# A change to a kernel

A Trainium2 kernel in Tile. Each change is traced through the code before it is run; then its result is given, and at the end why.

## The inputs

From the reference program:

~~~python
D_MODEL = 1024
BATCH = 1
SEQ = 512
DEPTH = 2
HEAD_DIM = 64
ROPE_DIM = HEAD_DIM // 4
ROPE_THETA = 500000.0
Q_BLOCK = 128
LN_EPS = 1e-5
DIFF_HEADS = 4
NSA_HEADS = 8
NSA_KV_HEADS = 2
NSA_CMP_LEN = 32
NSA_CMP_STRIDE = 16
NSA_CMP_HIDDEN = 256
NSA_SEL_LEN = 64
NSA_TOPK = 8
NSA_WINDOW = 512
NSA_Q_BLOCK = 64
NSA_N_BRANCH = 3
NSA_BIG = 1e4
NEG = -1e30
FOX_HEADS = D_MODEL // HEAD_DIM
FOX_WIDTH = FOX_HEADS * HEAD_DIM
D_FF = 4 * D_MODEL
ALPHA = (2 * DEPTH) ** 0.25
BETA = (8 * DEPTH) ** -0.25
N_EVEN = (DEPTH + 1) // 2
N_ODD = DEPTH // 2
DIFF_QK = DIFF_HEADS * 2 * HEAD_DIM
DIFF_V = DIFF_HEADS * 2 * HEAD_DIM
NSA_Q = NSA_HEADS * HEAD_DIM
NSA_KV = NSA_KV_HEADS * HEAD_DIM
EVEN_SPLITS = (DIFF_QK, DIFF_QK, DIFF_V, NSA_Q, NSA_KV, NSA_KV, NSA_KV, NSA_KV, NSA_KV, NSA_KV, NSA_HEADS * NSA_N_BRANCH)
EVEN_COLS = sum(EVEN_SPLITS)
EVEN_MIX = DIFF_V + NSA_Q
ODD_SPLITS = (FOX_WIDTH, FOX_WIDTH, FOX_WIDTH, FOX_HEADS)
ODD_COLS = sum(ODD_SPLITS)
DEPTH_2 = 1
def setup_inputs(seed=0):
    out = dict(first_inputs(seed))
    for name, value in second_inputs(seed + 1).items():
        if name != "x":
            out[name + "_2"] = value
    return out
def setup_inputs(seed=0):
    import zlib
    import numpy as np
    out = dict(_drawn_inputs(seed))
    spreads = {}
    factors = {'diff_subln': 23.651,
     'nsa_pe': 30.325,
     'nsa_cmp_b1': 56.516,
     'ctx_2': 8.0,
     'c_ctx_2': 8.0,
     'b_ada_2': 4.245,
     'ssd_conv_b_2': 8.0,
     'ssd_dt_bias_2': 3.251,
     'ssd_d_2': 35.161,
     'ssd_norm_w_2': 4.602,
     'pool_scale_2': 8.0,
     'ln1_b_2': 2.776,
     'ffn_conv_b_2': 8.0,
     'ln2_b_2': 2.852,
     'nsa_cmp_w1': 2.95}
    for name, (base, spread) in spreads.items():
        noise = np.random.default_rng([zlib.crc32(name.encode()), seed]).standard_normal(out[name].shape)
        drawn = base * np.exp(spread * noise) if base else spread * noise
        out[name] = __import__('jax').numpy.asarray(drawn.astype(out[name].dtype))
    for name, factor in factors.items():
        out[name] = (out[name] * factor).astype(out[name].dtype)
    return out
~~~

## The kernel

This version passes the check below. Parts that the changes do not touch are left out, as marked.

~~~python
import itertools
import math
from contextlib import ExitStack
import numpy as np
import concourse.bass as bass
import concourse.bacc as bacc
import concourse.tile as tile
from concourse import mybir
from concourse.bass_utils import run_bass_kernel_spmd
F32 = mybir.dt.float32
F32R = mybir.dt.float32r
BF16 = mybir.dt.bfloat16
AF = mybir.ActivationFunctionType
OP = mybir.AluOpType
AX = mybir.AxisListType
PSUM = bass.MemoryType.PSUM
DRAM = bass.MemoryType.DRAM
S = 512
D = 1024
T = 4
KT = 8
WT = 1024
ALPHA = 4.0 ** 0.25
# ... lines 24 to 60 left out
    half = 8
# ... lines 62 to 65 left out
        cs = np.ones((rows, len(pos)), f)
# ... lines 67 to 71 left out
    cs, sn = rope(np.arange(S), 128)
# ... lines 73 to 75 left out
    cs, sn = rope(16 * n + 31, 128)
# ... lines 77 to 83 left out
def _prepare(x):
    i = {k: np.asarray(v) for k, v in x.items()}
    a = {}
    xs = i["x"][0]
# ... lines 88 to 91 left out
    qa, ka, va, qn, kc, vc, ksl, vsl, kw, vw, g = (w[:, o[j]:o[j + 1]] for j in range(11))
# ... lines 93 to 103 left out
    q, k, v, fl = w[:, :1024], w[:, 1024:2048], w[:, 2048:3072], w[:, 3072:]
# ... lines 105 to 109 left out
    up = i["ffn_w_up_2"][0]
# ... lines 111 to 140 left out
    a["lng"] = i["ln_gain"].reshape(4, D)
    a["lnb"] = i["ln_bias"].reshape(4, D)
    a.update({"c_" + k: v for k, v in _constants().items()})
    return {k: np.ascontiguousarray(v) for k, v in a.items()}
ALL = slice(None)
class Cat:
    def __init__(self, a, b):
# ... lines 148 to 160 stand in the diff
        ps = ctx.enter_context(pool("ps", 2, PSUM))
        def bank(tag):
            return ps.tile([128, 512], F32, name=tag, tag=tag, bufs=2)
        def load_const(name, shape=None):
            src = I["c_" + name]
            t = const.tile(list(shape or src.shape), F32, name=name)
            SY.dma_start(t, src)
            return t
        def dump(name, ap):
            if name in dbg:
                SY.dma_start(dbg[name], ap)
# ... lines 172 to 176 left out
        def weight(name, j, n=1024, held=None):
            raw = wp.tile([128, WT], F32, name="wraw", bufs=WB[0])
            SY.dma_start(raw[:, :n], I[name][j])
            if held:
                hi = held[0].tile([128, WT], F32R, name="rhi", bufs=held[1])
                lo = held[0].tile([128, WT], F32R, name="rlo", bufs=held[1])
            else:
                hi = wp.tile([128, WT], F32R, name="whi", bufs=WB[1])
                lo = wp.tile([128, WT], F32R, name="wlo", bufs=WB[1])
            A.activation(hi[:, :n], raw[:, :n], AF.Copy)
            wsub[0].tensor_sub(lo[:, :n], raw[:, :n], f(hi[:, :n]))
            return hi, lo
        def mm3(o, wh, wl, xh, xl, start, stop):
            PE.matmul(o, wh, xh, start=start, stop=False)
            PE.matmul(o, wh, xl, start=False, stop=False)
            PE.matmul(o, wl, xh, start=False, stop=stop)
# ... lines 193 to 199 left out
        def proj(name, j, xh, xl, n=S, o=None):
# ... lines 201 to 225 left out
        xpool = ctx.enter_context(pool("xT"))
        dram = ctx.enter_context(pool("dram", 1, DRAM))
        ypool = ctx.enter_context(pool("y"))
        def new_x():
            return (xpool.tile([128, KT, S], F32R, name="xh"), xpool.tile([128, KT, S], F32R, name="xl"))
        xh, xl = new_x()
        ready = {4: weight("w0a", 4)}
        with pool("xraw", 4) as xr:
            for k in range(0, KT, 2):
                r = xr.tile([128, 2, S], F32, name="xraw")
                SY.dma_start(r, I["xT"][:, k:k + 2])
                A.activation(xh[:, k:k + 2], r, AF.Copy)
                V.tensor_sub(xl[:, k:k + 2], r, f(xh[:, k:k + 2]))
        mask = load_const("mask")
        ones = const.tile([128, 128], F32, name="ones")
        V.memset(ones, 1.0)
        epst = const.tile([128, 3], F32, name="epst")
# ... lines 243 to 251 stand in the diff
            V.reciprocal(z, z)
            V.tensor_mul(z, z, e)
            V.tensor_mul(e, z, z)
            V.tensor_scalar(dst, e, 1.0 / 17, None, op0=OP.mult)
            for k in range(7, 0, -1):
                V.scalar_tensor_tensor(dst, dst, 1.0 / (2 * k + 1), e, op0=OP.add, op1=OP.mult)
            V.scalar_tensor_tensor(dst, dst, 1.0, z, op0=OP.add, op1=OP.mult)
            V.tensor_scalar(z, y, 0.0, None, op0=OP.max)
            V.scalar_tensor_tensor(dst, dst, 2.0, z, op0=OP.mult, op1=OP.add)
        def rows(src_ap, n, off=0):
# ... lines 262 to 265 left out
            r = small.tile([128, 2], F32, name="rs")
# ... lines 267 to 273 left out
        HALVES = (slice(0, 512), slice(512, 1024))
        def norm(p, dst, y, s, eps, g, b, tag="z", direct=1):
# ... lines 276 to 308 left out
        def transpose_in(src, h, l, t, nk=KT, banks=("acc", "T")):
            for b in range(0, nk, 4):
                pt = bank(banks[b // 4])
                for k in range(4):
                    PE.transpose(pt[:, 128 * k:128 * k + 128], src[:, 128 * (b + k):128 * (b + k) + 128], ident)
                v = pt.rearrange("p (a c) -> p a c", a=4)
                ts = slice(128 * t, 128 * t + 128)
                dh, dl = (h[b // 4][:, :, ts], l[b // 4][:, :, ts]) if isinstance(h, list) else (h[:, b:b + 4, ts], l[:, b:b + 4, ts])
                A.activation(dh, v, AF.Copy)
                V.tensor_sub(dl, v, f(dh))
        def out_proj(name, nk, lh, ll, y, last, first=0):
            bk = [bank("S"), bank("S"), bank("T"), bank("T")]
            for c in range(nk // 2):
                wh, wl = weight(name, first + c)
                for t in range(T):
                    for kk in range(2):
                        k = 2 * c + kk
                        ts = slice(t * 128, t * 128 + 128)
                        ws = slice(kk * 512, kk * 512 + 512)
                        mm3(bk[t], lh[:, k, ts], ll[:, k, ts], wh[:, ws], wl[:, ws], k == 0, k == nk - 1)
            return bk
        def tokens_last(p, name, first, nk, lh, ll, done, held=None):
            w = [weight(name, first + c, held=(p, held or nk // 2)) for c in range(nk // 2)]
            for t in range(T):
                o = bank("o")
                ts = slice(t * 128, t * 128 + 128)
                for k in range(nk):
                    wh, wl = w[k // 2]
# ... lines 337 to 352 stand in the diff
            transpose_in(z, x2[0], x2[1], t)
        def ln_rows(p, g, b, tag="ln"):
            gt = p.tile([128, D], F32, name=tag + "g")
            bt = p.tile([128, D], F32, name=tag + "b")
# ... lines 357 to 392 stand in the diff
                    o = early[j] if c == 0 and j < 2 else proj(up, c * CH + j, xh, xl)
                    r = p.tile([128, S], F32, name="relu", bufs=2)
                    q = p.tile([128, S], F32, name="sqr", bufs=2)
                    A.activation(r, o, AF.Relu)
                    G.tensor_tensor(q, r, r, op=OP.mult)
                    A.activation(hh[:, j], r, AF.Square)
                    V.tensor_sub(hl[:, j], q, f(hh[:, j]))
                return hh, hl
            def add(c, t, half, o):
                ys = y[:, t, 512 * half:512 * half + 512]
# ... lines 403 to 406 left out
            for c in range(nc_):
                nh = up_chunk(c + 1) if c < nc_ - 1 else None
                if c == nc_ - 1:
                    finish()
                    gt, bt = ln_rows(p, g, b)
                    after = after(bt)
                    st = [sums2() for t in range(T)]
                    x2 = new_x()
                    def done(t, os_):
                        for half in range(2):
# ... lines 417 to 423 stand in the diff
                    bk = [bank(n) for n in order[turn % 3]]
                    turn += 1
                    for cc in range(CH // 2):
                        tick()
                        wh, wl = weight(dn, first + cc)
                        for t in range(T):
                            for kk in range(2):
                                k = 2 * cc + kk
                                ts = slice(t * 128, t * 128 + 128)
                                ws = slice(kk * 512, kk * 512 + 512)
# ... lines 434 to 438 left out
        def stack_q(at, h, l, tag="QS"):
            q = at.tile([128, 2, S], F32R, name=tag)
            SY.dma_start(f(q[0:64, 0]), f(h[0:64]))
            SY.dma_start(f(q[64:128, 0]), f(l[0:64]))
            SY.dma_start(f(q[0:64, 1]), f(h[64:128]))
            SY.dma_start(f(q[64:128, 1]), f(l[64:128]))
            return q
        def stack_k(k, src):
            for i in range(2):
# ... lines 448 to 454 stand in the diff
            score(s[:, :n], slice(128 * t, 128 * t + 128), n)
            m = small.tile([128, 1], F32, name="m", bufs=6)
            l = small.tile([128, 1], F32, name="l", bufs=6)
            P = at.tile([128, 256 if t < 2 else S], F32, name="Ps" if t < 2 else "P", bufs=pb[0])
            V.tensor_tensor_reduce(out=P[:, :n], in0=s[:, :n], in1=mask[:, 384 - 128 * t:512], op0=OP.add, op1=OP.min,
                                   scale=1.0, scalar=3e38, accum_out=m)
            A.activation(P[:, :n], P[:, :n], AF.Exp, bias=m, scale=-1.0, accum_out=l)
# ... lines 462 to 464 left out
            return at.tile([128, 1664], F32R, name="ph", bufs=pb[1]), at.tile([128, 1664], F32R, name="pl", bufs=pb[1])
# ... lines 466 to 476 left out
        def map_pt(at, score, r=None):
# ... lines 478 to 493 left out
            c = at.tile([128, S], F32, name="rx")
# ... lines 495 to 498 left out
        def weighted(o, i, v, ph, pl, kb, start, stop=False):
# ... lines 500 to 544 left out
        def conv_silu2(p, o, n, j, cw, bufs=2):
# ... lines 546 to 557 left out
        def hilo(h, l, src, scale=None):
            if scale is None:
                A.activation(h, src, AF.Copy)
                V.tensor_sub(l, src, f(h))
            else:
                A.activation(h, src, AF.Copy, scale=scale)
                V.scalar_tensor_tensor(l, src, scale, f(h), op0=OP.mult, op1=OP.subtract)
        def to_tokens(dst, tiles, nt, n):
            for t in range(nt):
# ... lines 567 to 569 left out
                dst(t, pt[:, :n])
        def decays(p, dtr, nt, tri):
# ... lines 572 to 578 stand in the diff
            n = nt * 16
            dav = R["dA"].rearrange("p a b -> p (a b)")
            for i, m in enumerate(("U", "L", "ones")):
                PE.matmul(o[:, 64 * i:64 * i + n], tri[m], dav, start=True, stop=True)
            R["cs"] = p.tile(sh, F32, name="cs")
            R["tot"] = p.tile(sh, F32, name="tot")
            ov = o[:, 0:192].rearrange("p (i a b) -> p i a b", i=3, b=16)
            V.tensor_copy(R["cs"][:, :, 0:8], ov[:, 0, 0:nt, 0:8])
            V.tensor_copy(R["cs"][:, :, 8:16], ov[:, 1, 0:nt, 8:16])
# ... lines 588 to 640 left out
        def ctx_states(p, slots, c):
# ... lines 642 to 647 left out
                st = small.tile([128, 2, 6], F32, name="st", bufs=8)
# ... lines 649 to 670 left out
            dtr = p.tile([128, 2, 16], F32, name="dtr")
# ... lines 672 to 691 left out
            for i, (a, b) in enumerate(((0, 1), (1, 0))):
                state_step(slots, states[0], R, a, 0, X, B[:, 0], B[:, 1], i == 0)
                yield 1
                state_step(slots, states[1], R, b, 1, X, B[:, 0], B[:, 1], i == 0)
                yield 1
        HP = 100000
        def weave(gens):
            order = sorted(((k + 0.5) / n, i) for i, (g, n) in enumerate(gens) for k in range(n))
# ... lines 700 to 721 stand in the diff
            A.activation(lams[:, 0:2], lams[:, 0:2], AF.Exp)
            V.tensor_sub(lams[:, 2:3], lams[:, 1:2], lams[:, 0:1])
            nlam = lams[:, 3:4]
            V.tensor_scalar(nlam, lams[:, 2:3], -LAM_INIT, None, op0=OP.add)
            sg = sb.tile([128, 1], F32, name="sg")
            SY.dma_start(sg, I["subln"])
            V.tensor_scalar(sg, sg, 1.0 - LAM_INIT, None, op0=OP.mult)
            KCS = sb.tile([128, 2, 32], F32R, name="KCS")
            KCL = sb.tile([128, 2, 32], F32R, name="KCL")
            VCJ = sb.tile([64, 2, 2, 128], F32R, name="VCJ")
# ... lines 732 to 746 stand in the diff
                    w = bass.AP(tensor=w.tensor, offset=w.offset, ap=[w.ap[0], [2, 16], [16, 31]])
                    V.tensor_tensor(ab[:, :, g, 0:31], w, pe[:, j, :, None].to_broadcast([128, 16, 31]), op=OP.add)
                parts = []
# ... lines 750 to 757 stand in the diff
                for c in range(4):
                    wh, wl = weight("cw1", j * 4 + c)
                    for kk in range(4):
                        jj = c * 4 + kk
                        ws = slice(kk * 256, kk * 256 + 256)
                        abh, abl = parts[jj // 8]
# ... lines 764 to 779 stand in the diff
                yield 1
                w2h, w2l = weight("cw2", j, 128)
                o2 = bank("acc")
                for c in range(2):
                    ws = slice(c * 64, c * 64 + 64)
                    if j == 0:
                        mm3(o2[0:64, 0:64], w2h[:, ws], w2l[:, ws], hth[:, c], htl[:, c], c == 0, c == 1)
# ... lines 787 to 795 stand in the diff
                    V.tensor_add(kx, kx, ksw)
                    kx3 = kx.rearrange("p (a b) -> p a b", a=2)
# ... lines 798 to 811 left out
            def gated_values():
                bk = [bank("acc"), bank("acc"), bank("o"), bank("o")]
                proj_tokens("w0g", 0, 2, 280, xh, xl, bk)
                for t in range(T):
                    src = bk[t][:, 0:256].rearrange("p (a b) -> p a b", a=4)
                    A.activation(VSW[:, t, :, 0:64], src, AF.Copy)
                    A.activation(GT[:, t], bk[t][:, 256:280], AF.Exp, scale=-1.0)
                    V.tensor_sub(VSW[:, t, :, 64:128], src, f(VSW[:, t, :, 0:64]))
                V.tensor_scalar(GT, GT, 1.0, None, op0=OP.add)
# ... lines 821 to 827 stand in the diff
                    PE.transpose(pt[:, 128 * t:128 * t + 128], v[:, 128 * t:128 * t + 128], ident)
                vh = at.tile([128, S], F32R, name="vh", bufs=1)
                vl = at.tile([128, S], F32R, name="vl", bufs=1)
# ... lines 831 to 838 stand in the diff
                e.tensor_tensor(sh, sh, C["sink"], op=OP.mult)
                e.tensor_tensor(xs, xs, C["cosk"], op=OP.mult)
# ... lines 841 to 850 stand in the diff
            LOV = "d3 g0".split()
# ... lines 852 to 860 stand in the diff
            def diff_score(h, i):
                r = slice(64 * i, 64 * i + 64)
                qh, ql, kh, kl = (x[r] for x in unit["d", h])
                def score(o, ts, n):
                    mm3(o, qh[:, ts], ql[:, ts], kh[:, 0:n], kl[:, 0:n], True, True)
                return score
            def diff_attend(h):
                ph, pl = pt = new_pt(at)
# ... lines 869 to 882 left out
                sq = at.tile([128, S], F32, name="sq", tag="fin", bufs=1)
# ... lines 884 to 886 left out
                for t in range(T):
                    PE.matmul(ss[:, t:t + 1], sq[:, 128 * t:128 * t + 128], ones[:, 0:1], start=True, stop=True)
                V.tensor_scalar(r[:, 0], ss[:, 0:T], 1.0 / 128, 1e-5, op0=OP.mult, op1=OP.add)
                G.tensor_tensor(r[:, 1], r[:, 0], epst[:, 2:3].to_broadcast([128, T]), op=OP.pow)
                rt = bank("T")
# ... lines 892 to 907 stand in the diff
                s = bank("S")
                for t in range(T):
                    for i in range(2):
                        c = (t * 2 + i) * 32
                        ts = slice(128 * t, 128 * t + 128)
                        PE.matmul(s[:, c:c + 32], q[:, i, ts], KCS[:, g], start=True, stop=False)
                        PE.matmul(s[:, c:c + 32], q[:, i, ts], KCL[:, g], start=False, stop=True)
                e = at.tile([128, T, 2, 32], F32, name="ce", bufs=1)
# ... lines 916 to 922 left out
                A.activation(e, e, AF.Exp, scale=-1.0)
# ... lines 924 to 926 left out
                G.tensor_tensor(e, e, vk, op=OP.mult)
                G.tensor_tensor(e, e, m[:, :, :, None].to_broadcast([128, T, 2, 32]), op=OP.mult)
# ... lines 929 to 940 stand in the diff
                res[:] = pt = new_pt(at)
                for t in range(T):
                    P, l = softmax_row(at, stacked(q, i, *kv[b], p // 2), t)
                    n = 128 * (t + 1)
                    (G if p in POOLN else V).tensor_scalar(P[:, :n], P[:, :n], l, GT[:, t, 3 * h + 1 + b:3 * h + 2 + b], op0=OP.mult, op1=OP.mult)
                    transpose_row(pt, P, t)
                    yield 1
            def nsa_weighted(p, b, o, pt):
                v = VSW[:, :, 2 * b + p // 2]
                for kb in range(T):
                    c = slice(128 * kb, 512)
                    first, last = b == 0 and kb == 0, b == 1 and kb == T - 1
                    if first:
                        PE.matmul(o[:, c], v[:, kb], pt_slice(pt[0], kb), start=True, stop=False)
                    PE.matmul(o[0:64, c], v[:, kb, 0:64], pt_slice(pt[1], kb), start=False, stop=False)
                    if not first:
# ... lines 957 to 962 stand in the diff
                    nsa_weighted(p, 0, o, pt)
                    yield from nsa_rows(p, i, 1, pt)
# ... lines 965 to 978 stand in the diff
            def step(fn, *a):
                fn(*a)
# ... lines 981 to 1001 stand in the diff
            bg.append(ada_rows(L.enter_context(pool("adap"))))
            xh, xl = mlp(p, 0, y, xh, xl, I["lng"][1], I["lnb"][1], lambda b: lambda src, q, x2, t: transpose_in(src, x2[0], x2[1], t))
            dump("y", y)
# ... lines 1005 to 1016 stand in the diff
                d = v.rearrange("p (a b) (z c) -> p a b z c", b=2, c=64)
                for i in range(2):
                    A.activation(d[:, :, i, i], src[:, :, i], AF.Copy)
                    V.tensor_sub(d[:, :, i, 1 - i], src[:, :, i], f(d[:, :, i, i]))
            early = proj_split("w1a", (0, 1), xh, xl)
            v0 = sb.tile([128, T, 4, 128], F32R, name="v0")
            bk = [bank("o"), bank("o"), bank("T"), bank("T")]
# ... lines 1024 to 1030 left out
                c = at.tile([128, S], F32, name="rx")
# ... lines 1032 to 1045 left out
                    h = at.tile([128, S], F32R, name="hi2")
                    l = at.tile([128, S], F32R, name="lo2")
# ... lines 1048 to 1064 left out
            def fox_attend(p):
                augment(p, *pairs[p])
                q, k, q2, k2 = pairs[p]
                for i in range(2):
# ... lines 1069 to 1071 left out
                    ph, pl = pt = new_pt(at)
                    for t in range(T):
                        P, l = softmax_row(at, score, t)
                        n = 128 * (t + 1)
                        (G if f"A{p}" in ONP1 else V).tensor_scalar(P[:, :n], P[:, :n], l, None, op0=OP.mult)
                        transpose_row(pt, P, t)
                        yield 1
                    o = bank("o")
                    for kb in range(T):
                        v = vt[2 * p + i][:, kb]
# ... lines 1082 to 1140 stand in the diff
            def slots(i, shape, dt, name):
                return p.tile(shape, dt, name=name, tag=("rhi", "rlo")[i], bufs=4)
            def last(b):
                sc, sh = ln_rows(p, ada[1], ada[0], "ada")
# ... lines 1145 to 1154 stand in the diff
            for t in range(T):
                SY.dma_start(keep2[128 * t:128 * t + 128], y[:, t])
            mAh = mp.tile([128, 4, S], F32R, name="mAh")
            mAl = mp.tile([128, 4, S], F32R, name="mAl")
            early = proj_split("w2a", (8, 9), xh, xl)
            bk = [bank("o"), bank("o"), bank("T"), bank("T")]
            proj_tokens("w2f", 0, 2, 272, xh, xl, bk)
            fhl = mp.tile([128, 2, T, 256], F32R, name="fhl")
            fh, fl = fhl[:, 0], fhl[:, 1]
            dtr = mp.tile([128, T, 16], F32, name="dtr")
# ... lines 1165 to 1173 left out
            V.tensor_scalar(ncs, R["cs"], -1.0, None, op0=OP.mult)
# ... lines 1175 to 1247 left out
                    e = p.tile([128, T, 128], F32, name="e0", tag=("cva", "cvh")[d], bufs=3)
# ... lines 1249 to 1327 left out
            cc = p.tile([128, 2, 128], F32, name="cc")
# ... lines 1329 to 1408 left out
            def done(t, o):
                gated(t, 1, o)
                _, q = norm(p, y[:, t], y[:, t], st[t], 1e-6, lnr[:, 0], lnr[:, 1])
                modulate(p, y[:, t], mean_after(q, bs), mdr[:, 0], mdr[:, 1], (xh, xl), t)
# ... lines 1413 to 1416 left out
        with pool("ffn") as p:
# ... lines 1418 to 1488 left out
            for cn, n in enumerate(sizes[:3]):
# ... lines 1490 to 1493 left out
                for j in range(n1):
                    if cn < 2 and j == n1 // 2:
                        down(cn, 1, k0, n, h)
                    up(nh, k1 + j, j)
                if cn == 2:
                    down(cn, 1, k0, n, h)
                h, k0 = nh, k1
            def done(t, os_):
                for half in range(2):
                    add(3, t, half, os_[half])
# ... lines 1504 to 1510 stand in the diff
    nc = bacc.Bacc("TRN2", target_bir_lowering=False, num_devices=1)
    I = {}
    feed = {}
    for k, v in arrays.items():
        feed["in_" + k] = v
        I[k] = nc.dram_tensor("in_" + k, v.shape, mybir.dt.from_np(v.dtype), kind="ExternalInput").ap()
# ... lines 1517 to 1521 left out
~~~

## The check

Each version is built for the chip and then run in the instruction-level simulator with its race detector on. The run must end, and the outputs must be finite and agree with the reference within bounds. A version can fail by a data race, a semaphore race, a deadlock, NaN or inf, wrong values, a read of memory that it has not written, or a refusal by the build. The simulator fills memory that was never written with NaN and refuses most reads of bytes that still belong to an earlier tile. Tile gives a tile its slot at its first write; tiles of one tag take their slots in the order in which the code first writes them, while other ready work may be reordered; a deadlock over slots is found when the kernel is built. The race detector takes semaphore waits and drains, with what follows from them, as order. Queue order serves between TensorE's matmuls and transposes, except in the row-tile case below; on another engine it does not order a compute instruction's write after an earlier compute instruction's read, whatever the distance. It also counts as data races, when nothing orders them, two engines on one PSUM bank and 32-partition quadrant, reads included; two matmuls from different row tiles of one tiling mode into one bank and quadrant; and two Pool instructions in which different Q7 cores both read or both write the same 16 partitions, the cores being counted from each operand's start partition. A wait on an engine's compute instruction covers its earlier compute instructions. Most reads of SBUF or PSUM bytes last written under another tensor's name are refused, padding included.

## Change 1, to the kernel above

~~~diff
--- before.py
+++ after.py
@@ -148,13 +148,19 @@
         self.a, self.b = a, b
     def __getitem__(self, i):
         return (self.a if i[1] < 4 else self.b)[i[0], i[1] % 4, i[2]]
+class Pairs:
+    def __init__(self, a, b, off):
+        self.a, self.b, self.off = a, b, off
+    def __getitem__(self, i):
+        k = i[1]
+        return (self.b if k & 2 else self.a)[i[0], self.off + 2 * (k // 4) + k % 2, i[2]]
 def body(tc, I, out, dbg=None):
     nc = tc.nc
     PE, V, A, G, SY = nc.tensor, nc.vector, nc.scalar, nc.gpsimd, nc.sync
     dbg = dbg or {}
     ctx = ExitStack()
     with ctx:
-        pool = lambda name, bufs=1, space=None: tc.tile_pool(name=name, bufs=bufs, **({"space": space} if space else {"reuse_waits": "tile"}))
+        pool = lambda name, bufs=1, space=None, **kw: tc.tile_pool(name=name, bufs=bufs, **kw, **({"space": space} if space else {"reuse_waits": "tile"}))
         const = ctx.enter_context(pool("const"))
         small = ctx.enter_context(pool("small", 3))
         wp = ctx.enter_context(pool("w", 3))
@@ -243,9 +249,8 @@
         V.memset(epst[:, 0:1], 1e-5)
         V.memset(epst[:, 1:2], 1e-6)
         V.memset(epst[:, 2:3], -0.5)
-        def softplus(p, dst, y, shape):
-            e = p.tile(shape, F32, name="spe")
-            z = p.tile(shape, F32, name="spz")
+        def softplus(tmp, dst, y):
+            e, z = tmp
             A.activation(e, y, AF.Abs)
             A.activation(e, e, AF.Exp, scale=-1.0)
             V.tensor_scalar(z, e, 2.0, None, op0=OP.add)
@@ -337,16 +342,16 @@
                     ws = slice(k % 2 * 512, k % 2 * 512 + 512)
                     mm3(o, lh[:, k, ts], ll[:, k, ts], wh[:, ws], wl[:, ws], k == 0, k == nk - 1)
                 done(t, o)
-        def tokens_both(p, name, first, nk, lh, ll, done, held=4):
-            w = [[weight(name, first[half] + c, held=(p, held) if half else None) for c in range(nk // 2)] for half in range(2)]
+        def tokens_both(p, name, ws, ks, lh, ll, done, held=4):
+            w = [[weight(name, j, held=(p, held) if half else None) for j in ws[half]] for half in range(2)]
             for t in range(T):
                 ts = slice(t * 128, t * 128 + 128)
                 os_ = [bank("S"), bank("o")]
                 for o, wt in zip(os_, w):
-                    for k in range(nk):
-                        wh, wl = wt[k // 2]
-                        ws = slice(k % 2 * 512, k % 2 * 512 + 512)
-                        mm3(o, lh[:, k, ts], ll[:, k, ts], wh[:, ws], wl[:, ws], k == 0, k == nk - 1)
+                    for i, k in enumerate(ks):
+                        wh, wl = wt[i // 2]
+                        cs = slice(i % 2 * 512, i % 2 * 512 + 512)
+                        mm3(o, lh[ALL, k, ts], ll[ALL, k, ts], wh[:, cs], wl[:, cs], i == 0, i == len(ks) - 1)
                 done(t, os_)
         def modulate(p, src, s, sc, sh, x2, t):
             z, _ = norm(p, None, src, s, 1e-6, sc, sh, tag="z2", direct=2)
@@ -357,36 +362,38 @@
             SY.dma_start(gt, rows(g, D))
             SY.dma_start(bt, rows(b, D))
             return gt, bt
-        def mixer_out(p, name, oT, resid, g, b):
-            b4 = [p.tile([128, 4, S], F32R, name="b4", tag="hid", bufs=4) for _ in range(4)]
-            bh, bl = Cat(b4[0], b4[1]), Cat(b4[2], b4[3])
-            a = slice(None)
-            for k in range(KT):
-                A.activation(bh[a, k, a], oT[:, k], AF.Copy)
-                V.tensor_sub(bl[a, k, a], oT[:, k], f(bh[a, k, a]))
-            y = ypool.tile([128, T, D], F32, name="y", tag="oy")
+        def out_part(name, half, cs, h, l, y, scale=1.0):
+            ws_ = [weight(name, 4 * half + c) for c in cs]
             for t in range(T):
-                SY.dma_start(y[:, t], resid[128 * t:128 * t + 128])
+                o = bank("acc")
+                ts = slice(128 * t, 128 * t + 128)
+                for n, (wh, wl) in enumerate(ws_):
+                    for kk in range(2):
+                        ws = slice(512 * kk, 512 * kk + 512)
+                        k = 2 * cs[n] + kk
+                        mm3(o, h[ALL, k, ts], l[ALL, k, ts], wh[:, ws], wl[:, ws], n + kk == 0, n == len(cs) - 1 and kk == 1)
+                ys = y[:, t, 512 * half:512 * half + 512]
+                V.scalar_tensor_tensor(ys, ys, scale, o, op0=OP.mult, op1=OP.add)
+        def out_last(p, name, cs, h, l, y, g, b):
             gt, bt = ln_rows(p, g, b)
-            xh, xl = new_x()
+            x2 = new_x()
             st = [sums2() for t in range(T)]
-            bk = out_proj(name, KT, bh, bl, y, None)
-            for t in range(T):
-                V.scalar_tensor_tensor(y[:, t, 0:512], y[:, t, 0:512], ALPHA, bk[t], op0=OP.mult, op1=OP.add, accum_out=st[t][:, 0:1])
-            def done(t, o):
-                V.scalar_tensor_tensor(y[:, t, 512:], y[:, t, 512:], ALPHA, o, op0=OP.mult, op1=OP.add, accum_out=st[t][:, 1:2])
+            def done(t, os_):
+                for half, o in enumerate(os_):
+                    ys = y[:, t, 512 * half:512 * half + 512]
+                    V.scalar_tensor_tensor(ys, ys, 1.0, o, op0=OP.mult, op1=OP.add, accum_out=st[t][:, half:half + 1])
                 norm(p, y[:, t], y[:, t], st[t], 1e-5, gt, bt)
-                transpose_in(y[:, t], xh, xl, t)
-            tokens_last(p, name, 4, KT, bh, bl, done)
-            return y, xh, xl
-        def mlp(p, layer, y, xh, xl, g, b, after):
+                transpose_in(y[:, t], x2[0], x2[1], t)
+            tokens_both(p, name, (cs, [4 + c for c in cs]), [2 * c + kk for c in cs for kk in range(2)], h, l, done)
+            return x2
+        def mlp(p, layer, y, xh, xl, g, b, after, hid=None):
             up, dn = f"m{layer}u", f"m{layer}d"
             order = (("S", "S", "T", "T"), ("o", "o", "S", "S"), ("T", "T", "o", "o"))
             turn = 0
             CH = 4
             def up_chunk(c):
-                hh = p.tile([128, CH, S], F32R, name="hh", tag="hid", bufs=4)
-                hl = p.tile([128, CH, S], F32R, name="hl", tag="hid", bufs=4)
+                hh = (hid or p).tile([128, CH, S], F32R, name="hh", tag="hid", bufs=4)
+                hl = (hid or p).tile([128, CH, S], F32R, name="hl", tag="hid", bufs=4)
                 early = proj_split(up, (0, 1), xh, xl) if c == 0 else []
                 for j in range(CH):
                     tick()
@@ -417,7 +424,7 @@
                             add(c, t, half, os_[half])
                         _, q = norm(p, y[:, t], y[:, t], st[t], 1e-5, gt, bt)
                         after(y[:, t], q, x2, t)
-                    tokens_both(p, dn, (c * CH // 2, 16 + c * CH // 2), CH, h[0], h[1], done)
+                    tokens_both(p, dn, [range(q + c * CH // 2, q + (c + 1) * CH // 2) for q in (0, 16)], range(CH), h[0], h[1], done)
                     continue
                 for half in range(2):
                     first = half * 16 + c * CH // 2
@@ -448,7 +455,7 @@
                 for half in (0, 64):
                     SY.dma_start(f(k[half:half + 64, i]), f(src[64 * i:64 * i + 64]))
             return k
-        pb = [4, 3]
+        pb = [4, 2]
         def softmax_row(at, score, t, tag="S"):
             n = 128 * (t + 1)
             s = bank(tag)
@@ -572,7 +579,7 @@
             sh = [128, nt, 16]
             R = {}
             R["dt"] = p.tile(sh, F32, name="dt")
-            softplus(p, R["dt"], dtr, sh)
+            softplus([p.tile(sh, F32, name="sp" + i) for i in "ez"], R["dt"], dtr)
             R["dA"] = p.tile(sh, F32, name="dA")
             V.tensor_tensor(R["dA"], R["dt"], tri["nega"][:, None, :].to_broadcast(sh), op=OP.mult)
             o = bank("o")
@@ -700,22 +707,26 @@
             with tc.high_priority(HP):
                 for _, i in order:
                     next(gens[i][0], None)
+        H = ctx.enter_context(ExitStack())
+        second = H.enter_context(pool("o2", side="right")).tile([128, 8, S], F32R, name="o2")
         with ExitStack() as L:
+            e0 = L.enter_context(pool("e0"))
             sb = L.enter_context(pool("l0"))
-            oT = ypool.tile([128, KT, S], F32, name="oT", tag="oy")
+            first = ypool.tile([128, 8, S], F32R, name="o1", tag="oy")
+            bh, bl = Pairs(first, second, 0), Pairs(first, second, 4)
             names = ("cosk", "sink", "cosc", "sinc", "validc", "maskc")
             C = {}
             for nme in names:
-                C[nme] = sb.tile(list(I["c_" + nme].shape), F32, name=nme)
+                C[nme] = (e0 if nme[3] == "k" else sb).tile(list(I["c_" + nme].shape), F32, name=nme)
                 SY.dma_start(C[nme], I["c_" + nme])
             pe = sb.tile([128, 2, 16], F32, name="pe")
             SY.dma_start(pe.rearrange("p a b -> p (a b)"), I["pe"])
             swap = [i + 8 if i < 8 else i - 8 if i < 16 else i for i in range(32)]
             at = L.enter_context(pool("attn", 2))
             wsub[0] = G
-            lp = at.tile([128, 4, 64], F32, name="lp", tag="hi2", bufs=1)
+            lp = e0.tile([128, 4, 64], F32, name="lp", tag="hi2")
             SY.dma_start(lp, bass.AP(tensor=I["lam"].tensor, offset=I["lam"].offset, ap=[[0, 128], [64, 4], [1, 64]]))
-            lpm = at.tile([128, 2, 64], F32, name="lpm", tag="lo2", bufs=1)
+            lpm = e0.tile([128, 2, 64], F32, name="lpm", tag="lo2")
             V.tensor_mul(lpm, lp[:, 0:4:2], lp[:, 1:4:2])
             lams = sb.tile([128, 4], F32, name="lams")
             V.tensor_reduce(lams[:, 0:2], lpm, axis=AX.X, op=OP.add)
@@ -732,15 +743,17 @@
             V.memset(f(VCJ), 0.0)
             def compress(j):
                 o = proj("w0a", j, xh, xl)
-                kc = oT[:, 1]
+                s1 = at.tile([128, 1664], F32, name="s1", tag="ph", bufs=pb[1])
+                s2 = at.tile([128, 1664], F32, name="s2", tag="pl", bufs=pb[1])
+                kc = s1[:, 0:512]
                 A.activation(kc, o, AF.Copy)
-                bl = oT[:, 2:4]
+                bl = s1[:, 512:1536].rearrange("p (a b) -> p a b", a=2)
                 SY.dma_start(bl[0:64, 0, :], kc[0:64, :])
                 SY.dma_start(bl[64:128, 0, 0:S - 1], kc[0:64, 1:S])
                 SY.dma_start(bl[0:64, 1, :], kc[64:128, :])
                 SY.dma_start(bl[64:128, 1, 0:S - 1], kc[64:128, 1:S])
                 yield 1
-                ab = oT[:, 6:8].rearrange("p a (b g n) -> p (a b) g n", g=2, n=32)
+                ab = s2[:, 0:1024].rearrange("p (b g n) -> p b g n", g=2, n=32)
                 G.memset(ab, 0.0)
                 for g in range(2):
                     w = bl[:, g, 0:2]
@@ -750,8 +763,7 @@
                 for a, (th, tl) in enumerate((("qh", "ql"), ("kh", "kl"))):
                     abh = at.tile([128, S], F32R, name="abh", tag=th, bufs=2)
                     abl = at.tile([128, S], F32R, name="abl", tag=tl, bufs=2)
-                    A.activation(abh, oT[:, 6 + a], AF.Copy)
-                    V.tensor_sub(abl, oT[:, 6 + a], f(abh))
+                    hilo(abh, abl, s2[:, 512 * a:512 * a + 512])
                     parts.append((abh, abl))
                 yield 1
                 o = bank("acc")
@@ -764,16 +776,15 @@
                         js = slice(jj % 8 * 64, jj % 8 * 64 + 64)
                         mm3(o[0:64, 0:256], abh[:, js], abl[:, js], wh[:, ws], wl[:, ws], jj == 0, jj == 15)
                     yield 1
-                b1 = oT[0:64, 1, 0:256]
+                b1 = s1[0:64, 0:256]
                 SY.dma_start(b1, bass.AP(tensor=I["cb1"].tensor, offset=I["cb1"].offset + j * 256, ap=[[0, 64], [1, 256]]))
-                hh = oT[0:64, 1, 256:512]
+                hh = s1[0:64, 256:512]
                 V.tensor_add(hh, o[0:64, 0:256], b1)
                 A.activation(hh, hh, AF.Gelu_apprx_tanh)
                 pt = bank("acc")
                 for c in range(2):
                     PE.transpose(pt[:, c * 64:c * 64 + 64], hh[:, c * 128:c * 128 + 128], ident[0:64, 0:64])
-                hth = at.tile([128, 2, 64], F32R, name="hth", bufs=1)
-                htl = at.tile([128, 2, 64], F32R, name="htl", bufs=1)
+                hth, htl = (lambda x: (x[:, 0], x[:, 1]))(at.tile([128, 2, 2, 64], F32R, name="hth", tag="ce", bufs=1))
                 ptv = pt[:, 0:128].rearrange("p (a b) -> p a b", a=2)
                 A.activation(hth, ptv, AF.Copy)
                 V.tensor_sub(htl, ptv, f(hth))
@@ -787,9 +798,9 @@
                     else:
                         mm3(o2[0:64, 0:64], hth[:, c], htl[:, c], w2h[:, ws], w2l[:, ws], c == 0, c == 1)
                 if j == 0:
-                    kx = oT[0:64, 5, 0:64]
+                    kx = s1[0:64, 1536:1600]
                     A.activation(kx, o2[0:64, 0:64], AF.Copy)
-                    ksw = oT[0:64, 5, 64:128]
+                    ksw = s1[0:64, 1600:1664]
                     V.stream_shuffle(ksw, kx, swap)
                     V.tensor_mul(kx, kx, C["cosc"][0:64])
                     V.tensor_mul(ksw, ksw, C["sinc"][0:64])
@@ -821,7 +832,7 @@
                 V.reciprocal(GT, GT)
             def diff_values(h):
                 o = proj("w0a", 6 + 3 * h, xh, xl)
-                v = at.tile([128, S], F32, name="rx")
+                v = e0.tile([128, S], F32, name="rx", bufs=2)
                 A.activation(v, o, AF.Copy)
                 pt = bank("acc")
                 for t in range(T):
@@ -831,8 +842,8 @@
                 hilo(vh, vl, pt)
                 return vh, vl
             def rope(o, scale, hi, lo):
-                xs = at.tile([128, S], F32, name="rx")
-                sh = at.tile([128, S], F32, name="rs", bufs=1)
+                xs = e0.tile([128, S], F32, name="rx", bufs=2)
+                sh = e0.tile([128, S], F32, name="rs")
                 A.activation(xs, o, AF.Copy)
                 V.stream_shuffle(sh, xs, swap)
                 e = rsub[0]
@@ -841,10 +852,11 @@
                 e.tensor_tensor(xs, xs, sh, op=OP.add)
                 A.activation(hi, xs, AF.Copy, scale=scale)
                 V.scalar_tensor_tensor(lo, xs, scale, f(hi), op0=OP.mult, op1=OP.subtract)
-            def pair_tile(j, scale, th="hi2", tl="lo2", n=2):
+            def pair_tile(j, scale, th="hi2", tl="lo2", n=1):
                 o = proj("w0a", j, xh, xl)
-                h = at.tile([128, S], F32R, name=th, bufs=n)
-                l = at.tile([128, S], F32R, name=tl, bufs=n)
+                tp = e0 if n == 1 else at
+                h = tp.tile([128, S], F32R, name=th, bufs=n)
+                l = tp.tile([128, S], F32R, name=tl, bufs=n)
                 rope(o, scale, h, l)
                 return h, l
             ROPEV = "d3".split()
@@ -852,9 +864,9 @@
             ONP = "D1 D3 N1 N2 N3".split()
             unit = {}
             def diff_project(h):
-                q = pair_tile(4 + 3 * h, -0.125, "qh", "ql")
-                yield 1
-                unit["d", h] = q + pair_tile(5 + 3 * h, 1.0, "kh", "kl")
+                q = pair_tile(4 + 3 * h, -0.125, "qh", "ql", 2)
+                yield 1
+                unit["d", h] = q + pair_tile(5 + 3 * h, 1.0, "kh", "kl", 2)
                 yield 1
                 unit["v", h] = diff_values(h)
                 yield 1
@@ -892,16 +904,17 @@
                 for t in range(T):
                     PE.transpose(rt[:, 128 * t:128 * t + 128], r[:, 1, t:t + 1].to_broadcast([128, 128]), ident)
                 A.activation(sq, rt, AF.Copy)
-                V.scalar_tensor_tensor(oT[:, h], o, sg, sq, op0=OP.mult, op1=OP.mult)
+                V.scalar_tensor_tensor(sq, o, sg, sq, op0=OP.mult, op1=OP.mult)
+                hilo(bh[ALL, h, ALL], bl[ALL, h, ALL], sq)
                 yield 1
             kv = {}
             NKS = sb.tile([128, 2, 2, S], F32R, name="NKS")
             NKL = sb.tile([128, 2, 2, S], F32R, name="NKL")
             def nsa_keys(b):
-                kh, kl = pair_tile(2 + b, 1.0, n=1)
+                kh, kl = pair_tile(2 + b, 1.0)
                 kv[b] = stack_k(NKS[:, b], kh), stack_k(NKL[:, b], kl)
             def nsa_project(p):
-                unit["n", p] = stack_q(at, *pair_tile(16 + p, -0.125, n=1), "QN")
+                unit["n", p] = stack_q(at, *pair_tile(16 + p, -0.125), "QN")
                 yield 1
             def cmp_scores(p):
                 g, q = p // 2, unit["n", p]
@@ -929,12 +942,16 @@
                 pt = bank("T")
                 for t in range(T):
                     PE.transpose(pt[0:64, 128 * t:128 * t + 128], e[:, t].rearrange("p a b -> p (a b)"), ident)
-                ch = at.tile([64, S], F32R, name="pch", bufs=1)
-                cl = at.tile([64, S], F32R, name="pcl", bufs=1)
+                ch = at.tile([64, S], F32R, name="pch", tag="vh", bufs=1)
+                cl = at.tile([64, S], F32R, name="pcl", tag="vl", bufs=1)
                 hilo(ch, cl, pt[0:64])
                 o = bank("o")
                 mm3(o, VCJ[0:64, g, 0], VCJ[0:64, g, 1], ch, cl, True, True)
-                V.tensor_add(oT[:, 4 + p], oT[:, 4 + p], o)
+                c = at.tile([128, S], F32, name="nt", bufs=1)
+                bhp, blp = bh[ALL, 4 + p, ALL], bl[ALL, 4 + p, ALL]
+                G.tensor_tensor(c, f(bhp), f(blp), op=OP.add)
+                V.tensor_add(c, c, o)
+                hilo(bhp, blp, c)
                 yield 1
             def nsa_rows(p, i, b, res):
                 q, h = unit["n", p], 2 * p + i
@@ -957,6 +974,7 @@
                         PE.matmul(o[:, c], v[:, kb], pt_slice(pt[0], kb), start=False, stop=last)
             def nsa_attend(p):
                 pt = []
+                s = at.tile([128, S], F32, name="nt", bufs=1)
                 for i in range(2):
                     yield from nsa_rows(p, i, 0, pt)
                     o = bank("o")
@@ -965,14 +983,16 @@
                     nsa_weighted(p, 1, o, pt)
                     c = at.tile([64, S], F32, name="jn", tag="fin", bufs=1)
                     A.activation(c, o[64:128], AF.Copy)
-                    V.tensor_add(oT[64 * i:64 * i + 64, 4 + p], o[0:64], c)
+                    V.tensor_add(s[64 * i:64 * i + 64], o[0:64], c)
+                    if i == 1:
+                        hilo(bh[ALL, 4 + p, ALL], bl[ALL, 4 + p, ALL], s)
                     yield 1
             def work(*gens):
                 for g in gens:
                     for _ in g:
                         pass
             POOLN, POOLD, SD = [i for i in range(4) if f"N{i}" in ONP], [i for i in range(4) if f"D{i}" in ONP], "SSSS"
-            ORDER = "d0 g0 D0 k0 n0 k1 c0 N0 n1 d1 c1 d2 N1 C0+C1 n3 D1 n2 N2 C2 D2 N3 d3 C3 D3"
+            ORDER = "d0 g0 D0 k0 n0 k1 c0 N0 n1 d1 c1 d2 N1 C0+C1 n3 D1 n2 N2 C2 D2 N3 d3 o0 o1 C3 D3"
             def chain(*gens):
                 for g in gens:
                     yield from g
@@ -981,21 +1001,31 @@
                 yield 1
             feed = {"d": diff_project, "n": nsa_project, "k": lambda b: step(nsa_keys, b), "g": lambda _: step(gated_values), "c": compress}
             take = {"d": diff_attend, "n": nsa_attend, "c": cmp_scores}
+            part = None
             for token in ORDER.split():
                 if token[0].isupper():
                     weave([(take[x[0].lower()](int(x[1])), {"D": 5, "N": 18, "C": 2}[x[0]]) for x in token.split("+")])
+                elif token[0] == "o":
+                    if part is None:
+                        part = xpool.tile([128, T, D], F32, name="part", tag="xh")
+                        for t in range(T):
+                            SY.dma_start(part[:, t], I["x"][128 * t:128 * t + 128])
+                    out_part("w0o", int(token[1]), (0, 2), bh, bl, part, ALPHA)
                 else:
                     wsub[0] = V if token in LOV else G
                     rsub[0] = V if token in ROPEV else G
                     work(feed[token[0]](int(token[1])))
-            dump("oT", oT)
+            y = ypool.tile([128, T, D], F32, name="y", tag="oy")
+            for t in range(T):
+                for hs in HALVES:
+                    SY.dma_start(y[:, t, hs], part[:, t, hs])
             if stop("mix0"):
                 return
         wsub[0] = V
         pb[:] = 4, 2
         with ExitStack() as L:
             p = L.enter_context(pool("ph0"))
-            y, xh, xl = mixer_out(p, "w0o", oT, I["x"], I["lng"][0], I["lnb"][0])
+            xh, xl = out_last(p, "w0o", (1, 3), bh, bl, y, I["lng"][0], I["lnb"][0])
             dump("y", y)
             if stop("x0a"):
                 return
@@ -1005,12 +1035,12 @@
             dump("xh", f(xh))
             if stop("x0"):
                 return
-            keep = dram.tile([S, D], F32, name="keep")
-            for t in range(T):
-                SY.dma_start(keep[128 * t:128 * t + 128], y[:, t])
+        H.close()
+        H = ctx.enter_context(ExitStack())
+        hid = H.enter_context(pool("hid", side="right"))
+        hid_tile = lambda shape, dt, name: hid.tile(shape, dt, name=name, tag="hid", bufs=4)
         with ExitStack() as L:
             sb = L.enter_context(pool("l1"))
-            oT = ypool.tile([128, KT, S], F32, name="oT", tag="oy")
             vt = {}
             def split_values(v, src, n):
                 src = src.rearrange("p (a b c) -> p a b c", b=2, c=64)
@@ -1082,59 +1112,64 @@
                         c = slice(128 * kb, 512)
                         PE.matmul(o[:, c], v, pt_slice(ph, kb), start=kb == 0, stop=False)
                         PE.matmul(o[:, c], v, pt_slice(pl, kb), start=False, stop=kb == T - 1)
-                    c = at.tile([128, S], F32, name="jn")
+                    if i == 0:
+                        jn = at.tile([128, S], F32, name="jn", tag="rx")
                     r, x = slice(64 * i, 64 * i + 64), slice(64 - 64 * i, 128 - 64 * i)
-                    A.activation(c[r], o[x], AF.Copy)
-                    V.tensor_add(oT[r, p], o[r], c[r])
+                    A.activation(jn[r], o[x], AF.Copy)
+                    V.tensor_add(jn[r], o[r], jn[r])
+                    if i == 1:
+                        hilo(bh[ALL, p, ALL], bl[ALL, p, ALL], jn)
                     yield 1
-            cp = L.enter_context(pool("cum"))
-            fb = cp.tile([128, 16], F32, name="fb")
+            cc = hid_tile([16, 4, S], F32R, "cc")
+            misc = hid_tile([128, 4, S], F32, "misc")
+            b4 = [hid_tile([128, 4, S], F32R, "b4") for _ in range(4)]
+            bh, bl = Cat(b4[2], b4[3]), Cat(b4[0], b4[1])
+            up, one_row = misc[:, 0], misc[0:16, 1:3]
+            small_ = misc[:, 3].rearrange("p (a b) -> p a b", b=16)
+            fb = small_[:, 0]
             SY.dma_start(fb, rows(I["fbias"], 16))
-            fl = cp.tile([128, T, 16], F32, name="fl")
+            fl, sp = small_[:, 4:8], small_[:, 8:12]
             for t in range(T):
                 V.tensor_add(fl[:, t], bk[t][:, 256:272], fb)
             V.tensor_scalar(fl, fl, -1.0, None, op0=OP.mult)
-            sp = cp.tile([128, T, 16], F32, name="sp")
-            softplus(cp, sp, fl, [128, T, 16])
+            softplus((small_[:, 12:16], small_[:, 16:20]), sp, fl)
             pairs = {p: fox_pair(p) for p in range(2)}
-            up = cp.tile([128, S], F32, name="upper")
             SY.dma_start(up, I["c_upper"])
             cs = bank("acc")
             for t in range(T):
                 PE.matmul(cs[0:16, 128 * t:], sp[:, t], up[:, 0:512 - 128 * t], start=t == 0, stop=t == T - 1)
-            cc = cp.tile([16, 4, S], F32R, name="cc")
             A.activation(cc[:, 0], cs[0:16], AF.Copy)
             V.tensor_sub(cc[:, 1], cs[0:16], f(cc[:, 0]))
             V.tensor_scalar(cc[:, 2:4], f(cc[:, 0:2]), -1.0, None, op0=OP.mult)
-            one_row = cp.tile([16, 2 * S], F32, name="one_row")
             G.memset(one_row, 1.0)
             aug = dram.tile([16, 8, S], F32, name="aug")
             SY.dma_start(aug[:, 0:2], f(cc[:, 0:2]))
             SY.dma_start(aug[:, 6:8], f(cc[:, 2:4]))
             for i in range(2):
-                SY.dma_start(aug[:, 2 + 2 * i:4 + 2 * i].rearrange("h r s -> h (r s)"), one_row)
-            ORDER1 = "v2 A0 v3 f2 A1 f3 A2 f4 A3 v4 v5 A4 f5 v6 f6 A5 f7 A6 v7 A7"
-            LOV1 = "f6 f7".split()
-            ONP1 = "".split()
+                SY.dma_start(aug[:, 2 + 2 * i:4 + 2 * i], one_row)
+            ORDER1 = "v2 v3 A0 f2 A1 f3 A2 v4 f4 A3 v5 A4 f5 f6 v6 A5 f7 v7 o1 A6 o0 A7"
+            LOV1 = "f3".split()
+            ONP1 = "A0 A2 A3".split()
             for token in ORDER1.split():
                 p = int(token[1])
                 if token[0] == "A":
                     weave([(fox_attend(int(x[1])), 10) for x in token.split("+")])
                 else:
                     wsub[0] = V if token in LOV1 else G
-                    if token[0] == "v":
+                    if token[0] == "o":
+                        out_part("w1o", p, (0, 1), bh, bl, y, ALPHA)
+                    elif token[0] == "v":
                         values(p)
                     else:
                         pairs[p] = fox_pair(p)
             wsub[0] = V
-            dump("oT", oT)
             if stop("mix1"):
                 return
         late = ctx.enter_context(pool("late"))
         states += [late.tile([128, 512], F32, name=f"state{d}") for d in range(2)]
         ssdc = ssd_consts(late)
         with pool("ph1") as p:
-            y, xh, xl = mixer_out(p, "w1o", oT, keep, I["lng"][2], I["lnb"][2])
+            xh, xl = out_last(p, "w1o", (2, 3), bh, bl, y, I["lng"][2], I["lnb"][2])
             dump("y", y)
             if stop("x1a"):
                 return
@@ -1145,10 +1180,11 @@
                 bs = row_sum(b)
                 return lambda src, q, x2, t: modulate(p, src, mean_after(q, bs), sc, sh, x2, t)
             bg.append(ctx_states(p, slots, ssdc))
-            xh, xl = mlp(p, 1, y, xh, xl, I["lng"][3], I["lnb"][3], last)
+            xh, xl = mlp(p, 1, y, xh, xl, I["lng"][3], I["lnb"][3], last, hid)
             dump("y", y)
             if stop("x1"):
                 return
+        H.close()
         with ExitStack() as L:
             mp = L.enter_context(pool("mix"))
             keep2 = dram.tile([S, D], F32, name="keep2")
@@ -1504,7 +1540,7 @@
                 norm(p, y[:, t], y[:, t], st[t], 1e-6, gt, bt)
                 for hs in HALVES:
                     SY.dma_start(out[0, 128 * t:128 * t + 128, hs], y[:, t, hs])
-            tokens_both(p, "w2d", (k0 // 2, 11 + k0 // 2), 4, h[0], h[1], done, 2)
+            tokens_both(p, "w2d", [range(q + k0 // 2, q + k0 // 2 + 2) for q in (0, 11)], range(4), h[0], h[1], done, 2)
 _OUT = (1, S, D)
 def kernel(**inputs):
     arrays = _prepare(inputs)
~~~

### Trace

1. Hunks in order.
- `Pairs` index class; `pool` takes `**kw`; `softplus` takes its temporaries.
- `tokens_both` takes weight and k lists; `mixer_out` becomes `out_part` (bank "acc") and `out_last`; `mlp` takes `hid`.
- `pb` goes from [4, 3] to [4, 2].
- Layer 0: `first` (tag "oy") and `second` (pool "o2") replace `oT`; new pool `e0`.
- `compress` scratch moves to `s1`, `s2` (tags "ph", "pl"); `hth` joins tag "ce".
- `rx`, `rs`, `hi2`, `lo2` move to `e0`.
- `diff_attend`, `cmp_scores`, `nsa_attend` write through `hilo`; `pch`, `pcl` join tags "vh", "vl"; new tag "nt".
- `ORDER` gains `o0 o1`; `part` takes tag "xh"; `y` is copied from `part`.
- Layer 1: pool "hid", `jn` on tag "rx", six `hid_tile` tiles, new `ORDER1`; `keep` is removed.
- Last `tokens_both` call is rewritten.

2. `Pairs`: index is `off + 2*(k//4) + k%2`, and `k & 2` picks `second`. k=0,1,4,5 give `first` 0,1,2,3; k=2,3,6,7 give `second` 0,1,2,3; `bl` adds 4. `out_part(..., (0, 2))` reads k=0,1,4,5, all in `first`. Writers are D0, D1, N0+C0, N1+C1, each before `o0` in `ORDER`. `out_last` with (1, 3) reads k=2,3,6,7, written by D2, D3, N2+C2, N3+C3.

3. Weights: `tokens_both` gets ws=((1,3),[5,7]), ks=[2,3,6,7]. i=0,1 use weight 1; i=2,3 use weight 3; weight c covers k=2c+kk as in `out_proj`. ALPHA enters once per half in `out_part`, and `out_last` uses 1.0. `mlp`, c=3 as an example: range(6,8) and range(22,24), equal to the old `first[half] + c`. Two unheld weights are live at once, the same count as the nk=4 calls; `WB` is left out.

4. Can `part` (tag "xh", one slot, 4·1024·4 = 16 KiB, equal to `xh`) get its slot? The last `xh` reader is `d3`, before `o0`; C3 and D3 call no `proj`. `y` needs the "oy" slot of `first`, whose last readers are the `o1` matmuls. `new_x()` in `out_last` then waits for the `part`→`y` DMAs. The chain has no cycle.

5. `s1`/`s2` on "ph"/"pl", 2 slots. `compress` finishes inside one token, and `s1` is dead after the `KCS` writes. Ranges in `s1`: 0:512, 512:1536, 1536:1600, 1600:1664, within 1664. Unwritten column 511 of `bl[64:128]`: `w` reaches 2·15+16·30 = 510, so it is never read. `s2[:, 0:1024]` is covered by `G.memset(ab, 0.0)`. In `nsa_attend` the pt tiles are consumed in sequence by `nsa_weighted`, so two slots turn over.

6. Tags "vh"/"vl", one slot, now shared by `vh` (from `d h`, read in `D h`) and `pch` (from `C p`). First writes in code order: vh0 (d0), read D0; vh1 (d1); vh2 (d2); pch0 (C0); pch1 (C1); then D1 reads vh1. With one slot, vh2 is first written after vh1 is released, that is after D1's value matmuls. That much holds with the unchanged `bufs=1`, provided D1 can be pulled ahead. New: pch0 and pch1 are first written after vh2, and the slot frees only after D2's matmuls. So C0 and C1 complete only after both D1 and D2.

7. Does D1 or D2 need a slot whose earlier tile waits on C0/C1? Tag "o": N1 takes two banks, then the `C0+C1` weave takes o(C0), o(C1), then D1 takes `o`. That D1 holds a bank named `o` shows in `V.scalar_tensor_tensor(sq, o, sg, sq, ...)`; its `bank(...)` line is left out. Whatever that tag is, the printed lines give a second path. `diff_attend` calls `rt = bank("T")`, and `cmp_scores` calls `pt = bank("T")`. pt(C0) and pt(C1) take both "T" slots, and each is released only after `hilo(ch, cl, pt[0:64])`, which is the first write of `pch`.

8. Following the T tiles of D1. `rt` of D1 comes after pt(C0), pt(C1) in write order, so it waits for `pch0`. `rt` follows the value matmuls, so vh1 could still be released without it if those use no "T" bank. vh2 is then written. pch0 needs vh2 released by D2's value matmuls. D2 starts with `new_pt(at)` on "ph"/"pl", first written after the pt tiles of D1 and N2. N2's pt tiles, two slots for four tiles, turn over only through `nsa_weighted` into `o = bank("o")`. That bank is first written after o(C0) and o(C1), written by `mm3(o, VCJ..., ch, cl, True, True)`, which reads `pch0`.

9. The cycle on printed lines: pch0 waits for vh2's release; that needs D2's matmuls on its pt; D2's pt is the fifth tile after N2's first and needs N2's third tile released; N2's `nsa_weighted` needs its "o" bank; that bank follows o(C0) in tag order; o(C0) needs pch0. The one unseen link is that `diff_attend(2)` reads `unit["v", 2]` against `ph, pl`; `diff_values` exists for that, and an unread `vh` would leave the head without values. Before the change `pch` had its own tag, so o(C0) had no such wait. This deadlock holds on every schedule and is found at build.

10. Tag "nt", one slot: s(N0), s(N1), c(C0), c(C1), s(N2), c(C2), s(N3), c(C3). Each is released by its own `hilo` before the next is written. It adds one more link to step 9, since s(N2) follows c(C0). Tag "ce": `hth` of c0, c1 is consumed before e(C0). `V.scalar_tensor_tensor(sq, o, sg, sq)` has one PSUM tensor input; `G.tensor_tensor(c, ...)` touches SBUF only.

11. Layer 1, tag "hid", 4 slots, six tiles. First writes: `misc` (`fb`), `cc`, then in A0 `bh[ALL,0]` = b4[2], `bl` = b4[0]. At A4 b4[3] and b4[1] need the slots of `misc` and `cc`, freed after the `aug` DMAs. `small_` ranges 0, 4:8, 8:12, 12:16, 16:20 are disjoint and each is written before reading. `o1`, `o0` read k=0..3 after A3. `jn` on "rx" is written in both halves before `hilo`; the other "rx" users are partly left out. `y` stays live from layer 0, so removing `keep` loses nothing.

12. Space: `second` adds 16 KiB, `pb[1]` saves 2·6656 B; the total cannot be formed from the printed lines.

13. Weighing: indices, scaling and operands close. The slot cycle of steps 6–9 through tags "vh", "ph" and "o" is structural and is met at build. A space refusal is possible but not shown and ranks below it. Forecast: a deadlock over slots.

Verdict before the run: it deadlocks (chance of passing: 14 in 100).

### Result

The version deadlocked.

~~~text
DeadlockException: Deadlock detected!
Tile nt_2002 (needed by I-2003, InstTensorTensor from kernel.py::952) is waiting for a slot of tag 'nt' (without tag= or offset=, a tile's tag is its name) of pool 'attn' (bufs=1); all of that tag's slots are held by nt_1956.
Tile T_2078 (needed by I-2079, InstMatmult from kernel.py::477) is waiting for a slot of tag 'T' (without tag= or offset=, a tile's tag is its name) of pool 'ps' (bufs=2); all of that tag's slots are held by T_1943, T_1989.
Tile vh_1612 (needed by I-1614, InstActivation from kernel.py::567) is waiting for a slot of tag 'vh' (without tag= or offset=, a tile's tag is its name) of pool 'attn' (bufs=1); all of that tag's slots are held by vh_1334.
Tile whi_3234 (needed by I-3236, InstActivation from kernel.py::192) is waiting for a slot of tag 'whi' (without tag= or offset=, a tile's tag is its name) of pool 'w' (bufs=2); all of that tag's slots are held by whi_3166, whi_3172.
Tile acc_3176 (needed by I-3177, InstMatmult from kernel.py::196) is waiting for a slot of tag 'acc' (without tag= or offset=, a tile's tag is its name) of pool 'ps' (bufs=2); all of that tag's slots are held by acc_1607, acc_3150.
Tile wraw_3515 (needed by I-3516, InstDMACopy from kernel.py::185) is waiting for a slot of tag 'wraw' (without tag= or offset=, a tile's tag is its name) of pool 'w' (bufs=2); all of that tag's slots are held by wraw_3232, wraw_3238.
If the tiles on a line above must be live at the same time, raise bufs= for their tag or give some of them another tag.
  line 1554, in kernel: with tile.TileContext(nc, schedule_with_timeline_sim=True) as tc:
~~~

## Trying a fix

Steps 6 and 7 found it: vh_1612 is d2's vh, vh_1334 is d1's, T_1943 and T_1989 are the pt banks of C0 and C1, and T_2078 is likely a row transpose in D1. nt_2002 waits behind C0's nt_1956. A short-lived tag cures it.

~~~diff
--- before.py
+++ after.py
@@ -943,6 +943,6 @@
                 for t in range(T):
                     PE.transpose(pt[0:64, 128 * t:128 * t + 128], e[:, t].rearrange("p a b -> p (a b)"), ident)
-                ch = at.tile([64, S], F32R, name="pch", tag="vh", bufs=1)
-                cl = at.tile([64, S], F32R, name="pcl", tag="vl", bufs=1)
+                ch = e0.tile([64, S], F32R, name="pch", tag="hi2", bufs=1)
+                cl = e0.tile([64, S], F32R, name="pcl", tag="lo2", bufs=1)
                 hilo(ch, cl, pt[0:64])
                 o = bank("o")
~~~

In `e0`, tags `hi2` and `lo2` hold the `pair_tile` tiles only until the `stack_k` or `stack_q` DMAs. `pch` of C0 then waits for n1, already past, and n3 waits for C1, so no use waits on a later D. The slots already hold 512 words per partition, so no space is added. What remains is a second fault in the unprinted lines, a space refusal or a failure in layer 1 that the deadlock hid. Chance of passing: 66 in 100.

The patched version passed the check.

The run confirms that taking `pch` and `pcl` off the "vh" and "vl" tags ends the deadlock; the patched version was not run on a chip. The patch cures the fault for the check and keeps the sharing. It adds waits: C0's `pch` waits for n1's `stack_q` copies, n3's pair waits for C1's `mm3`, and C2's `pch` waits for n2's `stack_q` copies. The reading of `T_2078` was a guess at left-out lines. The hunk's "ce" and "nt" sharing was not tested alone.

## Why change 1 failed

The deciding rule is Tile's: tiles of one tag are first written in code order, and a slot frees only after its tile's last use, read or write.

The one-slot `vh` and the part `d1 … d2 … C0+C1 … D1` of `ORDER` also stand in the passing kernel. There `pch` and `pcl` had their own tags, so both "T" banks drained and D1 ran.

The build yields no kernel.

On a chip. The build stops while the instructions are being ordered, so no program exists and nothing reaches a chip.

The trace in hindsight. Steps 6 and 7 decided it: `pch` queued on "vh", both "T" banks held. The trace then closed a longer cycle than the reported one.

Step 8 is false in "vh2 is then written": the message shows that tile still waiting, likely because D1 needs "T" before its value matmuls, in left-out lines. Step 9's cycle through "ph" and "o" lies behind that stall. Its "fifth tile after N2's first" is the fourth after, on printed lines.

Steps 3, 7, 8, 9 and 11 rested partly on left-out lines. The message gives "whi" and "wraw" two slots. The patched version's run settles space, "xh", "oy" and "hid" for the build and the simulator.

To carry over. When a tile is moved onto another tile's one-slot tag to save SBUF, list that tag's first writes in code order. Check that the readers of every tile queued ahead can run without a slot, here a PSUM bank, that only the moved tile's write would free.
